# PEER value sweep: gate tiles made stationary, rows accumulated token-major in six PSUM banks, then transposed back for the residual

A Trainium2 kernel in raw Bass, reviewed for correctness before it was run.

## The reference

~~~python
import math
import jax, jax.numpy as jnp
from jax import lax
import numpy as np
D_MODEL = 1024
BATCH = 1
SEQ = 128
DEPTH = 2
DEC_BATCH = 1
DEC_SEQ = 256
PAST_LEN = 128
GRID_W = 64
ROPE_BASE = 10000.0
N_HEADS = 8
N_KV_HEADS = 2
GROUPS = N_HEADS // N_KV_HEADS
HEAD_DIM = 64
WINDOW = 128
BLOCK = 128
Q_DIM = N_HEADS * HEAD_DIM
KV_DIM = N_KV_HEADS * HEAD_DIM
POOL_SIZES = (2, 4, 8, 16)
N_POOL_GROUPS = len(POOL_SIZES)
POOL_DIM = D_MODEL // 2
POOL_GROUP_DIM = POOL_DIM // N_POOL_GROUPS
IN_DIM = Q_DIM + 2 * KV_DIM + POOL_DIM
MIX_OUT = Q_DIM + POOL_DIM
CONV_DIM = D_MODEL
CONV_WIDTH = 31
N_KEYS = 128
N_EXPERTS = N_KEYS * N_KEYS
PEER_HEADS = 8
PEER_QDIM = 256
PEER_HALF = PEER_QDIM // 2
PEER_TOPK = 16
PEER_CHUNK = 128
N_ATTN_LAYERS = (DEPTH + 1) // 2
N_CONV_LAYERS = DEPTH // 2
EPS = 1e-6
NEG = -1e30
kernel_name = "hybrid_prefix_diffusion_step"
def rms_norm(x, g):
    xf = x.astype(jnp.float32)
    y = xf * lax.rsqrt(jnp.mean(xf * xf, axis=-1, keepdims=True) + EPS)
    return (y * g.astype(jnp.float32)).astype(x.dtype)
def layer_norm(x, g, b):
    xf = x.astype(jnp.float32)
    mu = jnp.mean(xf, axis=-1, keepdims=True)
    var = jnp.mean(jnp.square(xf - mu), axis=-1, keepdims=True)
    y = (xf - mu) * lax.rsqrt(var + EPS)
    return (y * g.astype(jnp.float32) + b.astype(jnp.float32)).astype(x.dtype)
def adaln(cvec, w, b):
    m = jax.nn.silu(cvec) @ w + b
    return jnp.split(m[:, None, :], 6, axis=-1)
def modulate(h, shift, scale):
    return h * (1 + scale) + shift
def _rotate(x, ang):
    m = ang.shape[-1]
    cos = jnp.cos(ang)[:, None, :]
    sin = jnp.sin(ang)[:, None, :]
    x1, x2 = x[..., :m], x[..., m:]
    return jnp.concatenate([x1 * cos - x2 * sin, x2 * cos + x1 * sin], axis=-1)
def axial_rope(x):
    S = x.shape[1]
    n_rows = S // GRID_W
    rows = jnp.repeat(jnp.arange(n_rows, dtype=jnp.float32), GRID_W)
    cols = jnp.tile(jnp.arange(GRID_W, dtype=jnp.float32), n_rows)
    half = HEAD_DIM // 2
    quarter = half // 2
    freqs = ROPE_BASE ** (-jnp.arange(quarter, dtype=jnp.float32) / quarter)
    xf = x.astype(jnp.float32)
    xr = _rotate(xf[..., :half], rows[:, None] * freqs[None, :])
    xc = _rotate(xf[..., half:], cols[:, None] * freqs[None, :])
    return jnp.concatenate([xr, xc], axis=-1).astype(x.dtype)
def sink_softmax(logits, sink):
    sk = jnp.broadcast_to(sink.astype(jnp.float32).reshape(N_KV_HEADS, GROUPS)[None, :, :, None, None],
                          logits.shape[:-1] + (1,))
    p = jax.nn.softmax(jnp.concatenate([logits, sk], axis=-1), axis=-1)
    return p[..., :-1]
def context_attention(q, k, v, sink):
    B, S = q.shape[0], q.shape[1]
    nb = S // BLOCK
    scale = HEAD_DIM ** -0.5
    qb = q.reshape(B, nb, BLOCK, N_KV_HEADS, GROUPS, HEAD_DIM).transpose(1, 0, 2, 3, 4, 5)
    def blk(qn):
        s = jnp.einsum('bqkgd,bskd->bkgqs', qn, k).astype(jnp.float32) * scale
        p = sink_softmax(s, sink).astype(v.dtype)
        return jnp.einsum('bkgqs,bskd->bqkgd', p, v)
    o = lax.map(blk, qb)
    return o.transpose(1, 0, 2, 3, 4, 5).reshape(B, S, Q_DIM)
def latent_attention(q, k, v, ck, cv, sink):
    B, S = q.shape[0], q.shape[1]
    nb = S // BLOCK
    P = ck.shape[1]
    scale = HEAD_DIM ** -0.5
    qb = q.reshape(B, nb, BLOCK, N_KV_HEADS, GROUPS, HEAD_DIM).transpose(1, 0, 2, 3, 4, 5)
    pad = ((0, 0), (BLOCK, BLOCK), (0, 0), (0, 0))
    kp = jnp.pad(k, pad).reshape(B, nb + 2, BLOCK, N_KV_HEADS, HEAD_DIM)
    vp = jnp.pad(v, pad).reshape(B, nb + 2, BLOCK, N_KV_HEADS, HEAD_DIM)
    kw = jnp.concatenate([kp[:, :-2], kp[:, 1:-1], kp[:, 2:]], axis=2).transpose(1, 0, 2, 3, 4)
    vw = jnp.concatenate([vp[:, :-2], vp[:, 1:-1], vp[:, 2:]], axis=2).transpose(1, 0, 2, 3, 4)
    qpos = jnp.arange(nb)[:, None] * BLOCK + jnp.arange(BLOCK)[None, :]
    kpos = (jnp.arange(nb)[:, None] - 1) * BLOCK + jnp.arange(3 * BLOCK)[None, :]
    valid = ((jnp.abs(qpos[:, :, None] - kpos[:, None, :]) <= WINDOW)
             & (kpos >= 0)[:, None, :] & (kpos < S)[:, None, :])
    def blk(args):
        qn, kn, vn, mn = args
        s_ctx = jnp.einsum('bqkgd,bpkd->bkgqp', qn, ck).astype(jnp.float32) * scale
        s_loc = jnp.einsum('bqkgd,bskd->bkgqs', qn, kn).astype(jnp.float32) * scale
        s_loc = jnp.where(mn[None, None, None], s_loc, NEG)
        p = sink_softmax(jnp.concatenate([s_ctx, s_loc], axis=-1), sink).astype(vn.dtype)
        return (jnp.einsum('bkgqp,bpkd->bqkgd', p[..., :P], cv)
                + jnp.einsum('bkgqs,bskd->bqkgd', p[..., P:], vn))
    o = lax.map(blk, (qb, kw, vw, valid))
    return o.transpose(1, 0, 2, 3, 4, 5).reshape(B, S, Q_DIM)
def multiscale_pool(u, w_pool, pool_scale):
    B, S, _ = u.shape
    uf = u.astype(jnp.float32)
    cs = jnp.pad(lax.cumsum(uf, axis=1), ((0, 0), (1, 0), (0, 0)))
    t = jnp.arange(S)
    outs = []
    for g, w in enumerate(POOL_SIZES):
        lo = jnp.clip(t - w // 2, 0, S)
        hi = jnp.clip(t + (w - w // 2), 0, S)
        sl = slice(g * POOL_GROUP_DIM, (g + 1) * POOL_GROUP_DIM)
        csg = cs[:, :, sl]
        mean = (csg[:, hi] - csg[:, lo]) / (hi - lo).astype(jnp.float32)[None, :, None]
        outs.append(mean - uf[:, :, sl])
    pooled = jnp.stack(outs, axis=2).astype(u.dtype)
    mixed = jnp.einsum('bsgc,gcd->bsgd', pooled, w_pool).reshape(B, S, POOL_DIM)
    return mixed * pool_scale
def _split_in(proj):
    q = proj[..., :Q_DIM]
    k = proj[..., Q_DIM:Q_DIM + KV_DIM]
    v = proj[..., Q_DIM + KV_DIM:Q_DIM + 2 * KV_DIM]
    u = proj[..., Q_DIM + 2 * KV_DIM:]
    return q, k, v, u
def attn_pool_context(h, w_in, sink, w_pool, pool_scale, w_out):
    B, S, _ = h.shape
    q, k, v, u = _split_in(h @ w_in)
    q = q.reshape(B, S, N_HEADS, HEAD_DIM)
    k = k.reshape(B, S, N_KV_HEADS, HEAD_DIM)
    v = v.reshape(B, S, N_KV_HEADS, HEAD_DIM)
    att = context_attention(q, k, v, sink)
    pool = multiscale_pool(u, w_pool, pool_scale)
    out = jnp.concatenate([att, pool], axis=-1) @ w_out
    return out, k, v
def attn_pool_latent(h, ck, cv, w_in, sink, w_pool, pool_scale, w_out):
    B, S, _ = h.shape
    q, k, v, u = _split_in(h @ w_in)
    q = axial_rope(q.reshape(B, S, N_HEADS, HEAD_DIM))
    k = axial_rope(k.reshape(B, S, N_KV_HEADS, HEAD_DIM))
    v = v.reshape(B, S, N_KV_HEADS, HEAD_DIM)
    att = latent_attention(q, k, v, ck, cv, sink)
    pool = multiscale_pool(u, w_pool, pool_scale)
    return jnp.concatenate([att, pool], axis=-1) @ w_out
def conformer_conv(h, w1, b1, w_dw, b_dw, ln_g, ln_b, w2, b2):
    a = h @ w1 + b1
    a = a[..., :CONV_DIM] * jax.nn.sigmoid(a[..., CONV_DIM:])
    a = lax.conv_general_dilated(a, w_dw[:, None, :].astype(a.dtype), window_strides=(1,),
                                 padding=((CONV_WIDTH // 2, CONV_WIDTH // 2),),
                                 dimension_numbers=('NWC', 'WIO', 'NWC'),
                                 feature_group_count=CONV_DIM) + b_dw
    a = jax.nn.silu(layer_norm(a, ln_g, ln_b))
    return a @ w2 + b2
def peer(h, w_q, sub_keys, u_tab, v_tab):
    B, S, D = h.shape
    T = B * S
    x = h.reshape(T, D)
    q = (x @ w_q).reshape(T, PEER_HEADS, 2, PEER_HALF)
    s = jnp.einsum('thpc,hpnc->thpn', q, sub_keys).astype(jnp.float32)
    s1, i1 = lax.top_k(s[:, :, 0], PEER_TOPK)
    s2, i2 = lax.top_k(s[:, :, 1], PEER_TOPK)
    cand = (s1[..., :, None] + s2[..., None, :]).reshape(T, PEER_HEADS, PEER_TOPK * PEER_TOPK)
    cidx = (i1[..., :, None] * N_KEYS + i2[..., None, :]).reshape(T, PEER_HEADS, PEER_TOPK * PEER_TOPK)
    top_s, pos = lax.top_k(cand, PEER_TOPK)
    idx = jnp.take_along_axis(cidx, pos, axis=-1).reshape(T, PEER_HEADS * PEER_TOPK)
    g = jax.nn.softmax(top_s, axis=-1).reshape(T, PEER_HEADS * PEER_TOPK).astype(x.dtype)
    nc = T // PEER_CHUNK
    def chunk_fn(args):
        xc, ic, gc = args
        uc = jnp.take(u_tab, ic, axis=0)
        a = jnp.einsum('cd,ckd->ck', xc, uc)
        wgt = gc * jax.nn.gelu(a, approximate=False)
        vc = jnp.take(v_tab, ic, axis=0)
        return jnp.einsum('ck,ckd->cd', wgt, vc)
    y = lax.map(chunk_fn, (x.reshape(nc, PEER_CHUNK, D),
                           idx.reshape(nc, PEER_CHUNK, -1),
                           g.reshape(nc, PEER_CHUNK, -1)))
    return y.reshape(B, S, D)
def setup_inputs(seed: int = 0) -> dict:
    key = jax.random.key(seed)
    ks = iter(jax.random.split(key, 40))
    nrm = lambda shape, s=1.0: jax.random.normal(next(ks), shape, jnp.float32) * s
    D = D_MODEL
    L, LA, LC = DEPTH, N_ATTN_LAYERS, N_CONV_LAYERS
    return {
        'x_prompt': nrm((BATCH, SEQ, D)),
        'x_sample': nrm((DEC_BATCH, DEC_SEQ, D)),
        'c': nrm((DEC_BATCH, D)),
        'cache_k': nrm((DEC_BATCH, LA, PAST_LEN, N_KV_HEADS, HEAD_DIM)),
        'cache_v': nrm((DEC_BATCH, LA, PAST_LEN, N_KV_HEADS, HEAD_DIM)),
        'c_ctx': nrm((D,)),
        'mod_w': nrm((L, D, 6 * D), 0.5 * D ** -0.5),
        'mod_b': nrm((L, 6 * D), 0.02),
        'norm_mix_g': 1.0 + nrm((L, D), 0.1),
        'norm_ffn_g': 1.0 + nrm((L, D), 0.1),
        'w_in': nrm((LA, D, IN_DIM), D ** -0.5),
        'attn_sink': nrm((LA, N_HEADS)),
        'w_pool': nrm((LA, N_POOL_GROUPS, POOL_GROUP_DIM, POOL_GROUP_DIM), POOL_GROUP_DIM ** -0.5),
        'pool_scale': 1.0 + nrm((LA, POOL_DIM), 0.1),
        'w_out': nrm((LA, MIX_OUT, D), MIX_OUT ** -0.5),
        'conv_w1': nrm((LC, D, 2 * CONV_DIM), D ** -0.5),
        'conv_b1': nrm((LC, 2 * CONV_DIM), 0.02),
        'conv_dw': nrm((LC, CONV_WIDTH, CONV_DIM), CONV_WIDTH ** -0.5),
        'conv_dw_b': nrm((LC, CONV_DIM), 0.02),
        'conv_ln_g': 1.0 + nrm((LC, CONV_DIM), 0.1),
        'conv_ln_b': nrm((LC, CONV_DIM), 0.02),
        'conv_w2': nrm((LC, CONV_DIM, D), CONV_DIM ** -0.5),
        'conv_b2': nrm((LC, D), 0.02),
        'peer_wq': nrm((L, D, PEER_HEADS * PEER_QDIM), D ** -0.5),
        'peer_keys': nrm((L, PEER_HEADS, 2, N_KEYS, PEER_HALF), PEER_HALF ** -0.5),
        'peer_u': nrm((L, N_EXPERTS, D), D ** -0.5),
        'peer_v': nrm((L, N_EXPERTS, D), 1.0),
        'final_norm_g': 1.0 + nrm((D,), 0.1),
    }
def reference(x_prompt, x_sample, c, cache_k, cache_v, c_ctx, mod_w, mod_b, norm_mix_g, norm_ffn_g,
              w_in, attn_sink, w_pool, pool_scale, w_out, conv_w1, conv_b1, conv_dw, conv_dw_b,
              conv_ln_g, conv_ln_b, conv_w2, conv_b2, peer_wq, peer_keys, peer_u, peer_v, final_norm_g):
    xp = x_prompt
    xs = x_sample
    new_k = []
    new_v = []
    for l in range(DEPTH):
        j = l // 2
        mp = adaln(c_ctx[None, :], mod_w[l], mod_b[l])
        ms = adaln(c, mod_w[l], mod_b[l])
        hp = modulate(rms_norm(xp, norm_mix_g[l]), mp[0], mp[1])
        hs = modulate(rms_norm(xs, norm_mix_g[l]), ms[0], ms[1])
        if l % 2 == 0:
            op, kc, vc = attn_pool_context(hp, w_in[j], attn_sink[j], w_pool[j], pool_scale[j], w_out[j])
            os_ = attn_pool_latent(hs, cache_k[:, j], cache_v[:, j], w_in[j], attn_sink[j],
                                   w_pool[j], pool_scale[j], w_out[j])
            new_k.append(kc)
            new_v.append(vc)
        else:
            op = conformer_conv(hp, conv_w1[j], conv_b1[j], conv_dw[j], conv_dw_b[j],
                                conv_ln_g[j], conv_ln_b[j], conv_w2[j], conv_b2[j])
            os_ = conformer_conv(hs, conv_w1[j], conv_b1[j], conv_dw[j], conv_dw_b[j],
                                 conv_ln_g[j], conv_ln_b[j], conv_w2[j], conv_b2[j])
        xp = xp + mp[2] * op
        xs = xs + ms[2] * os_
        hp = modulate(rms_norm(xp, norm_ffn_g[l]), mp[3], mp[4])
        hs = modulate(rms_norm(xs, norm_ffn_g[l]), ms[3], ms[4])
        xp = xp + mp[5] * peer(hp, peer_wq[l], peer_keys[l], peer_u[l], peer_v[l])
        xs = xs + ms[5] * peer(hs, peer_wq[l], peer_keys[l], peer_u[l], peer_v[l])
    y_prompt = rms_norm(xp, final_norm_g)
    y_sample = rms_norm(xs, final_norm_g)
    state_k = jnp.stack(new_k, axis=1)
    state_v = jnp.stack(new_v, axis=1)
    return (y_prompt, y_sample, state_k, state_v)
_drawn_inputs = setup_inputs
def setup_inputs(seed=0):
    import zlib
    import numpy as np
    out = dict(_drawn_inputs(seed))
    spreads = {}
    factors = {'attn_sink': 6.1,
     'conv_b1': 4.651,
     'conv_dw_b': 3.775,
     'conv_ln_b': 4.989,
     'conv_b2': 3.75}
    for name, (base, spread) in spreads.items():
        noise = np.random.default_rng([zlib.crc32(name.encode()), seed]).standard_normal(out[name].shape)
        drawn = base * np.exp(spread * noise) if base else spread * noise
        out[name] = __import__('jax').numpy.asarray(drawn.astype(out[name].dtype))
    for name, factor in factors.items():
        out[name] = (out[name] * factor).astype(out[name].dtype)
    return out
~~~

## The kernel before

This version passed the check below.

Parts that the change does not touch are left out, as marked.

~~~python
from contextlib import ExitStack
import concourse.bass as bass
from concourse import mybir
import numpy as np
ALU = mybir.AluOpType
ACT = mybir.ActivationFunctionType
AX = mybir.AxisListType
F32 = mybir.dt.float32
F32R = mybir.dt.float32r
BF16 = mybir.dt.bfloat16
U32 = mybir.dt.uint32
P = 128
D = 1024
KC = D // P
CTX = 128
LAT = 256
T = CTX + LAT
NT = T // P
DEPTH = 2
EPS = 1e-6
NEG = -1e30
GRID_W = 64
HEAD_DIM = 64
N_HEADS = 8
PAIRS = N_HEADS // 2
SCALE = HEAD_DIM ** -0.5
WINDOW = 128
PAST = 128
ROW = CTX + 2 * (PAST + LAT)
POOL_SIZES = (2, 4, 8, 16)
NG = len(POOL_SIZES)
PAD = max(POOL_SIZES) // 2
POOL_W = PAD + CTX + PAD + LAT + PAD
CONV_WIDTH = 31
CPAD = CONV_WIDTH // 2
CONV_IN = CPAD + CTX + CPAD + LAT + CPAD
CONV_OUT = CONV_IN - 2 * CPAD
CONV_DVE = 6
N_KEYS = 128
PEER_HEADS = 8
HS = 2 * PEER_HEADS
TOPK = 16
LOWEST = -3.0e38
TOK = 4
CHUNK = 32
NCHUNK = T // CHUNK
GBLOCKS = T // TOK
TAIL = 4
UBLOCKS = N_KEYS - GBLOCKS - TAIL
QUAD = 4
HEAD = 2 * QUAD * CHUNK
HOTS = 4
SETS = CHUNK // TOK
WORK = 16600
RING = 4
LEAD = 2
MOD_BLOCKS = DEPTH * 6 * KC
SUM_BLOCKS = MOD_BLOCKS - KC
MSLOTS = 4
MOD_EARLY = 4 * KC
MOD_FIRST = KC
LATE_MODS = MOD_EARLY - 12
MOD_ROUNDS = (SUM_BLOCKS - MOD_EARLY) // MSLOTS
SEGMENTS = [("in", 10), ("out", 8), ("wq0", HS), ("u0", N_KEYS), ("v0", N_KEYS),
# ... lines 65 to 71 left out
BLOCKS = _m
AHEAD = 10 + LEAD
SEGS = ((0, 0, CTX), (1, CTX, LAT))
def since(engine, semaphore, count):
    if isinstance(count, int) and count <= 0:
        return
    engine.wait_ge(semaphore, count)
def rounds(engine, count, body, peel=False):
    if peel:
        body(0)
# ... lines 82 to 110 left out
def build(nc, io):
    ctx = ExitStack()
    with ctx:
        def sb(name, shape, dt=F32):
            return ctx.enter_context(nc.sbuf_tensor(name, shape, dt))
        def sem(name):
            return ctx.enter_context(nc.semaphore(name))
# ... lines 118 to 149 left out
        ps = ctx.enter_context(nc.psum_tensor("ps", [P, 8, 512], F32))
        PROJ = 0
        ACC = 2
# ... lines 153 to 158 left out
        place = [0]
        def region(*shape, at=None):
            if at is not None:
                place[0] = at
# ... lines 163 to 179 left out
        v_at = place[0]
        v_nat = region(NT, P)
        u_pad = region(NG, POOL_W)
        sums_at = place[0]
# ... lines 184 to 193 left out
        shift_rows = work[0:2, sums_at + 5 * D:sums_at + 6 * D]
        assert qk_at + 3 * D <= v_at and sums_at + 6 * D <= place[0]
        a_pad = region(KC, CONV_IN, at=0)
        conv = region(KC, CONV_OUT)
        conv_sq = region(KC, CONV_OUT)
        glu = region(2, 2, T)
        odd = region(2, CONV_OUT)
        stage = region(2, N_KEYS, CHUNK, at=0)
        s_all = region(NT, HS, N_KEYS, at=0)
        vals = region(NT, HS, TOPK)
        key_us = region(NT, HS, TOPK)
        key_f = region(HS // 2, TOPK)
        pos_u = region(3, P // 2)
        pos_f = region(2, P // 2)
        top = region(P // 2)
        after_topk = place[0]
        sel = region(4, NT, P, at=max(after_topk, 2 * N_KEYS * CHUNK))
        gsum = region(2, NT * PEER_HEADS)
        col_key = region(2, T)
        col_g = region(3, T)
        col_b = region(T // 2).bitcast(BF16)
        after_cols = place[0]
        cand = hf[:, :, :].rearrange("p k t -> p (k t)")[:, 0:PEER_HEADS // 2 * TOPK * TOPK].rearrange(
            "p (h a b) -> p h a b", a=TOPK, b=TOPK)
        g_in = region(2, NCHUNK, QUAD * CHUNK, at=after_cols)
        wf = region(2, T)
        a_in = region(4, T, at=2 * N_KEYS * CHUNK)
        small_loaded = sem("small_loaded")
        keys_loaded = sem("keys_loaded")
        first_loaded = sem("first_loaded")
        c_loaded = sem("c_loaded")
        mod_raw = [sem(f"mod_raw{j}") for j in range(MSLOTS)]
        raw_ready = [sem(f"raw_ready{j}") for j in range(RING)]
        consts_ready = sem("consts_ready")
        pads_ready = sem("pads_ready")
        iota_ready = sem("iota_ready")
        c_ready = sem("c_ready")
        shift_loaded = [sem(f"shift_loaded{k}") for k in range(KC)]
        shift_summed = sem("shift_summed")
        shift_copied = sem("shift_copied")
        shift_done = sem("shift_done")
        mod_summed = sem("mod_summed")
        mod_ready = sem("mod_ready")
        scales_ready = sem("scales_ready")
        hi_ready = sem("hi_ready")
        lo_ready = sem("lo_ready")
        block_done = sem("block_done")
        proj_taken = sem("proj_taken")
        sq_ready = sem("sq_ready")
        stat_ready = sem("stat_ready")
        var_ready = sem("var_ready")
        std_ready = sem("std_ready")
        z_ready = sem("z_ready")
        hi_part = sem("hi_part")
        operand_ready = sem("operand_ready")
# ... lines 249 to 259 left out
        pt_done = sem("pt_done")
        pt_copied = sem("pt_copied")
        att_done = sem("att_done")
        att_taken = sem("att_taken")
        window_done = sem("window_done")
        pooled_ready = sem("pooled_ready")
        mixed_done = sem("mixed_done")
        mixed_taken = sem("mixed_taken")
        state_out = sem("state_out")
        s_done = sem("s_done")
        s_taken = sem("s_taken")
        a_stored = [sem(f"a_stored{j}") for j in range(4)]
        top_ready = sem("top_ready")
        exp_done = sem("exp_done")
        sel_ready = sem("sel_ready")
        cols_done = sem("cols_done")
        hot_ready = sem("hot_ready")
        g_done = sem("g_done")
        g_taken = sem("g_taken")
        g_begun = [sem(f"g_begun{j}") for j in range(2)]
        g_stored = [sem(f"g_stored{j}") for j in range(2)]
        a_loaded = [sem(f"a_loaded{j}") for j in range(4)]
        g_loaded = [sem(f"g_loaded{j}") for j in range(2)]
        w_ready = sem("w_ready")
        whi_ready = sem("whi_ready")
        wlo_ready = sem("wlo_ready")
        y_done = sem("y_done")
        x_ready = sem("x_ready")
        glu_out = sem("glu_out")
        tap_done = sem("tap_done")
        conv_ready = sem("conv_ready")
        diag_ready = sem("diag_ready")
        diag_used = sem("diag_used")
        conv_done = sem("conv_done")
        conv_taken = sem("conv_taken")
        mean_done = sem("mean_done")
        centred = sem("centred")
        csq_ready = sem("csq_ready")
        out_ready = sem("out_ready")
        out_stored = sem("out_stored")
        a_dram = nc.dram_tensor("a_dram", (N_KEYS, P, T), F32).ap()
        g_dram = nc.dram_tensor("g_dram", (NCHUNK, P, N_KEYS * CHUNK), F32).ap()
        g_quads = g_dram.rearrange("c p (q i t) -> p q c (i t)", i=QUAD, t=CHUNK)
        def one(ap, n):
            return ap[bass.ds(n, 1)].rearrange("a p n -> (a p) n")
        def mod_col(layer, part, k, group):
            return mod[:, (layer * 6 + part) * KC + k, group:group + 1]
        NORMS = [(l, w) for l in range(DEPTH) for w in range(2)]
        small = [
            (sink[:, :], io["sink"]), (pool_scale[:, :], io["pool_scale"]),
            (b1[:, :], io["b1"]), (dw[:, :, :], io["dw"]), (cvecs[:, :, :], io["cvecs"]),
            (turn[:, :], io["c_turn"]), (cos, io["c_cos"]), (sin, io["c_sin"]),
            (mask, io["c_mask"]), (inv, io["c_inv"]), (w_pool, io["w_pool"]), (cache_k, io["cache_k"]),
            (cache_v, io["cache_v"]),
        ]
        block = ctx.enter_context(nc.Block())
        @block.sync
        def _(sp):
# ... lines 318 to 323 left out
            def load(name, n, m_mod):
                sp.dma_start(raw[:, m_mod % RING, :], one(io[name], n)).then_inc(raw_ready[m_mod % RING], 16)
            def stream(name, first, count, body):
                m0 = M0[name] + first
                if count == body:
                    for j in range(body):
                        sp.wait_ge(lo_ready, m0 + j - RING + 1)
                        load(name, first + j, m0 + j)
                    return
                with sp.Fori(0, count // body) as i:
# ... lines 334 to 368 left out
            for layer in range(DEPTH):
# ... lines 370 to 395 left out
                def beside(i, j, more):
                    sp.wait_ge(lo_ready, i * 8 + (v0 + j + 1))
                    if more or j < 8 - RING:
                        load(name, i * 8 + (j + RING), v0 + j)
# ... lines 400 to 435 left out
        def _(pool):
# ... lines 437 to 440 left out
            def low(m, j):
                pool.wait_ge(hi_ready, m + 1)
                nc.gpsimd.tensor_tensor(w_lo[:, j % RING, :], raw[:, j % RING, :],
                                        w_hi[:, j % RING, :].bitcast(F32), ALU.subtract).then_inc(lo_ready, 1)
            for m in range(AHEAD):
                low(m, m)
            pool.wait_ge(small_loaded, 16 * len(small))
            pool.wait_ge(proj_taken, R0["in"] + 9)
            steps = [0]
            def settle(ins):
# ... lines 451 to 476 left out
        def _(act):
# ... lines 478 to 482 left out
            def high(i, step, m, wait_free=True):
                count = i * (16 * step // RING) + 16 * (m // RING + 1)
                act.wait_ge(raw_ready[m % RING], count)
                if wait_free:
                    act.wait_ge(block_done, i * step + (m - RING + 1))
                nc.scalar.activation(w_hi[:, m % RING, :], raw[:, m % RING, :], ACT.Copy).then_inc(hi_ready, 1)
            def ahead(i, step, m):
                if m + LEAD < BLOCKS:
                    high(i, step, m + LEAD, wait_free=m + LEAD >= RING)
            def projected(i, step, m):
                act.wait_ge(block_done, i * step + (m + 1))
            def conditioning(n):
                act.wait_ge(c_loaded, 16 * n)
# ... lines 496 to 509 left out
            def normalise(n):
                root(T)
                if n == 0:
                    for m in range(LEAD):
                        high(0, 0, m, wait_free=False)
                    act.wait_ge(shift_summed, 1)
                    nc.scalar.activation(shift_rows, ps[0:2, ACC + 2:ACC + 4, :].rearrange("p a b -> p (a b)"),
                                         ACT.Copy).then_inc(shift_copied, 1)
                if n == 2 * DEPTH:
                    return
# ... lines 520 to 526 left out
            def high_operand(k):
                nc.scalar.activation(h_hi[:, k, :], hf[:, k, :], ACT.Copy).then_inc(hi_part, 1)
            def gated(name, layer, part):
                m0 = M0[name]
                act.wait_ge(mod_ready, [MOD_EARLY - 2 * KC, SUM_BLOCKS][layer] // MSLOTS)
                with act.Fori(0, 2) as i:
                    for j in range(4):
                        ahead(i, 4, m0 + j)
                        projected(i, 4, m0 + j)
                        for g, start, n in SEGS:
# ... lines 537 to 539 left out
                            last = nc.scalar.activation(
                                hf[:, bass.ds(k, 1), start:start + n],
                                ps[:, PROJ + (R0[name] + j) % 2, start:start + n].unsqueeze(1), ACT.Identity,
                                scale=mod[:, col, g:g + 1].rearrange("p a b -> p (a b)"), bias=bias)
                        last.then_inc(proj_taken, 1)
            def attention():
                act.wait_ge(small_loaded, 16 * len(small))
# ... lines 547 to 558 left out
                for c in range(10):
# ... lines 560 to 574 left out
                    else:
                        last = nc.scalar.activation(hf[:, 0, :], src[:, 0:T], ACT.Copy)
                    last.then_inc(proj_taken, 1)
                act.wait_ge(v_done, 1)
                nc.scalar.activation(v_nat.rearrange("p n d -> p (n d)"), ps[:, PROJ, 0:T], ACT.Copy).then_inc(v_taken, 1)
                act.wait_ge(v_taken, 1)
                act.dma_start(io["state_k"], qk[:, 4, 0:CTX]).then_inc(state_out, 16)
                act.dma_start(io["state_v"], v_nat[:, 0, :]).then_inc(state_out, 16)
                def transposed(n):
# ... lines 584 to 587 left out
                    nc.scalar.activation(first, ps[:, 6, :], ACT.Copy)
                    nc.scalar.activation(rest, ps[:, 7, 0:ROW - 512], ACT.Copy).then_inc(pt_copied, 1)
                def pair(c):
                    act.wait_ge(att_done, 2 * c + 2)
                    nc.scalar.activation(hf[:, c, :], ps[:, PROJ + c % 2, 0:T], ACT.Copy).then_inc(att_taken, 1)
                    act.wait_ge(att_taken, c + 1)
                    high_operand(c)
# ... lines 595 to 611 left out
            def convolution():
                def gates(i):
                    for j in range(4):
# ... lines 615 to 618 left out
                        if j % 2 == 0:
                            since(act, glu_out, i * 2)
                            nc.scalar.activation(glu[:, s, 0, :], src, ACT.Sigmoid,
                                                 bias=b1[:, bass.ds(i * 2 + (KC + s), 1)]).then_inc(proj_taken, 1)
                        else:
                            nc.scalar.activation(glu[:, s, 1, :], src, ACT.Identity,
                                                 bias=b1[:, bass.ds(i * 2 + s, 1)]).then_inc(proj_taken, 1)
                rounds(act, 4, gates, peel=True)
                for c in range(KC - CONV_DVE):
# ... lines 628 to 652 left out
            def scores(layer):
# ... lines 654 to 658 left out
                def queries(i):
                    def query(j):
# ... lines 661 to 664 left out
                        nc.scalar.activation(ga[:, j, :], ps[:, PROJ + (r0 + j) % 2, 0:T],
                                             ACT.Copy).then_inc(proj_taken, 1)
                    def take(j):
                        act.wait_ge(s_done, i * 4 + (layer * HS + j + 1))
                        nc.scalar.activation(
                            s_all[:, :, bass.ds(i * 4 + j, 1), :].rearrange("p n a k -> p n (a k)"),
                            ps[:, ACC + j, 0:T].rearrange("p (n k) -> p n k", n=NT), ACT.Copy).then_inc(s_taken, 1)
                    query(0)
                    query(1)
# ... lines 674 to 680 left out
            def gelu(layer, i, step, m, r, count):
                j = count % 4
                projected(i, step, m)
                since(act, a_stored[j], i * (4 * step) + 16 * (layer * N_KEYS // 4 + count // 4))
                nc.scalar.activation(ga[:, j, :], ps[:, PROJ + r % 2, 0:T], ACT.Gelu).then_inc(proj_taken, 1)
                act.wait_ge(proj_taken, i * step + (r + 1))
                act.dma_start(one(a_dram, i * step + count), ga[:, j, :]).then_inc(a_stored[j], 16)
            def experts(layer):
                m0, r0 = M0[f"u{layer}"], R0[f"u{layer}"]
                def plain(i, first=0, count=4):
                    for j in range(first, first + count):
                        ahead(i, 4, m0 + j)
                        gelu(layer, i, 4, m0 + j, r0 + j, j)
                rounds(act, UBLOCKS // 4 - 1, plain, peel=layer == 0)
                plain(0, UBLOCKS - 4, 3)
# ... lines 696 to 698 left out
                def with_table(i):
                    for j in range(2 * SETS):
                        b = UBLOCKS + j
                        ahead(i, 2 * SETS, m0 + b)
                        gelu(layer, i, 2 * SETS, m0 + b, r0 + b, b)
                        s = j // SETS
                        if j % SETS == 0:
# ... lines 706 to 709 left out
                        nc.scalar.activation(
                            stage[:, s, :, tok:tok + TOK].rearrange("p k t -> p t k"),
                            ps[:, ACC + j % HOTS, :].rearrange("p (t k) -> p t k", k=N_KEYS), ACT.Copy).then_inc(g_taken, 1)
                        if j % SETS == SETS - 1:
                            act.wait_ge(g_taken, i * (2 * SETS) + (layer * GBLOCKS + j + 1))
                            flat = stage[:, s].rearrange("p k t -> p (k t)")
                            chunk = one(g_dram, i * 2 + s)
                            act.dma_start(chunk[:, 0:HEAD], flat[:, 0:HEAD]).then_inc(g_begun[s], 16)
                            act.dma_start(chunk[:, HEAD:], flat[:, HEAD:]).then_inc(g_stored[s], 16)
                rounds(act, GBLOCKS // (2 * SETS), with_table, peel=layer == 0)
                plain(0, UBLOCKS + GBLOCKS, TAIL)
                v0 = M0[f"v{layer}"]
                def sweep(i, j, more=True):
                    act.wait_ge(block_done, i * 8 + (v0 + j - 1))
                    act.wait_ge(w_ready, i * 8 + (layer * N_KEYS + j + 1))
                    nc.scalar.activation(g_hi[:, j % 2, :], wf[:, j % 2, :], ACT.Copy).then_inc(whi_ready, 1)
                    if more:
                        high(i, 8, v0 + j + LEAD)
                if layer == 0:
                    for j in range(8):
                        sweep(0, j)
                    conditioning(2)
                with act.Fori(1 - layer, N_KEYS // 8 - 1) as i:
                    for j in range(8):
                        sweep(i, j)
                for j in range(8):
                    sweep(N_KEYS // 8 - 1, j, more=layer == 0 or j + LEAD < 8)
                for k in range(KC):
                    act.wait_ge(x_ready, layer * KC + k + 1)
                    nc.scalar.activation(hf[:, k, :], x[:, k, :], ACT.Square).then_inc(sq_ready, 1)
            for layer in range(DEPTH):
                normalise(2 * layer)
                [attention, convolution][layer]()
                normalise(2 * layer + 1)
                scores(layer)
                experts(layer)
            normalise(2 * DEPTH)
        @block.vector
        def _(dve):
            order = [0]
            def settle(ins):
                order[0] += 1
                ins.then_inc(dve_order, 1)
                dve.wait_ge(dve_order, order[0])
            tt = nc.vector.tensor_tensor
            ts = nc.vector.tensor_scalar
            stt = nc.vector.scalar_tensor_tensor
            def broad(ap, shape, *axes):
                for a in axes:
                    ap = ap.unsqueeze(a)
                return ap.broadcast_to(shape)
            nc.vector.memset(ones[:, :], 1.0).then_inc(consts_ready, 1)
            nc.vector.memset(u_pad, 0.0).then_inc(pads_ready, 1)
            dve.wait_ge(first_loaded, 5 * 16)
            def mod_group(i, step, block, k, g):
                if k == 0 and g == 0:
                    since(dve, mod_ready, i * (step // MSLOTS) + block // MSLOTS)
                if g == 0:
# ... lines 768 to 771 left out
            def mod_bias(i, step, block):
                dve.wait_ge(mod_summed, i * (2 * step) + (2 * (block + MSLOTS)))
                at = bass.ds(i * step + (block + KC), MSLOTS)
                tt(mod[:, at, :], sums[:, :, :], broad(mod_b[:, at], [P, MSLOTS, 2], 2), ALU.add).then_inc(mod_ready, 1)
            def mod_four(i):
                for k in range(MSLOTS):
# ... lines 778 to 780 left out
            def mod_scales(norms):
                for n in norms:
                    layer, which = NORMS[n]
                    at = (layer * 6 + 3 * which + 1) * KC
                    last = stt(scales[:, n], mod[:, at:at + KC, :], 1.0, broad(gains[:, n, :], [P, KC, 2], 2),
                               ALU.add, ALU.mult)
                last.then_inc(scales_ready, 1)
            parts = [0]
            def pipelined(first, second):
                for k in range(KC + 1):
                    if k < KC:
# ... lines 792 to 805 left out
            def normalise(n):
# ... lines 807 to 809 left out
                if n == 2 * DEPTH:
                    for k in range(KC):
                        stt(hf[:, k, :], x[:, k, :], gains[:, n, k:k + 1], r, ALU.mult, ALU.mult).then_inc(out_ready, 1)
                    return
                if n == 0:
# ... lines 815 to 843 left out
            def residual(name, k):
                dve.wait_ge(proj_taken, R0[name] + k + 1)
                settle(tt(x[:, k, :], x[:, k, :], hf[:, k, :], ALU.add))
                square(k)
# ... lines 848 to 911 left out
            def convolution():
                def product(i, s):
                    dve.wait_ge(proj_taken, i * 4 + (R0["w1"] + 2 * s + 2))
                    for g, start, n in SEGS:
                        at = CPAD * (g + 1) + start
                        last = tt(a_pad[:, bass.ds(i * 2 + s, 1), at:at + n],
                                  glu[:, s, 0:1, start:start + n], glu[:, s, 1:2, start:start + n], ALU.mult)
                    last.then_inc(glu_out, 1)
                def taps(k, first, end):
                    if first == 0:
                        dve.wait_ge(glu_out, k + 1)
# ... lines 923 to 962 left out
            def top_keys(layer):
# ... lines 964 to 1036 left out
                settle(nc.vector.reciprocal(gsum[:, 1, :], gsum[:, 0, :]))
                tt(e, e, broad(gsum[:, 1, :], [P, NT * PEER_HEADS, TOPK], 2), ALU.mult).then_inc(sel_ready, 1)
                dve.wait_ge(cols_done, layer + 1)
                for s in range(2):
# ... lines 1041 to 1062 left out
            def sweep(layer):
                base = layer * N_KEYS
                def eight(i, mods):
                    for j in range(8):
                        dve.wait_ge(a_loaded[j % 4], i * 32 + (16 * (base // 4 + j // 4 + 1)))
                        if j % 4 == 0:
                            dve.wait_ge(g_loaded[j // 4], i * 16 + 16 * (base // 8 + 1))
                        tt(wf[:, j % 2, :].rearrange("p (c t) -> p c t", t=CHUNK),
                           a_in[:, j % 4, :].rearrange("p (c t) -> p c t", t=CHUNK),
                           g_in[:, j // 4, :, (j % 4) * CHUNK:(j % 4 + 1) * CHUNK], ALU.mult).then_inc(w_ready, 1)
                        if mods:
                            mod_group(i, MSLOTS, MOD_EARLY - MSLOTS, j // 2, j % 2)
                        dve.wait_ge(whi_ready, i * 8 + (base + j + 1))
                        tt(g_lo[:, j % 2, :], wf[:, j % 2, :], g_hi[:, j % 2, :].bitcast(F32),
                           ALU.subtract).then_inc(wlo_ready, 1)
                    if mods:
                        mod_bias(i, MSLOTS, MOD_EARLY - MSLOTS)
                if layer == 0:
                    eight(0, False)
                    settle(nc.vector.memset(a_pad, 0.0))
                    dve.wait_ge(c_ready, 3)
                    for j in range(4):
                        dve.wait_ge(a_stored[j], 16 * (N_KEYS // 4))
                    with dve.Fori(1, MOD_ROUNDS + 1) as i:
                        eight(i, True)
                with dve.Fori(0 if layer else MOD_ROUNDS + 1, N_KEYS // 8) as i:
                    eight(i, False)
                if layer == 0:
                    dve.wait_ge(mod_ready, SUM_BLOCKS // MSLOTS)
                    at = (6 + 2) * KC
                    settle(tt(gb2[:, :, :], mod[:, at:at + KC, :], broad(cvecs[:, 3, :], [P, KC, 2], 2), ALU.mult))
                    mod_scales([2, 3])
                for k in range(KC):
                    if k < KC - 1:
                        dve.wait_ge(y_done, layer * (KC - 1) + k + 1)
                    else:
                        dve.wait_ge(block_done, M0[f"v{layer}"] + N_KEYS)
                    for g, start, n in SEGS:
                        cols = slice(start, start + n)
                        last = stt(x[:, k, cols], ps[:, (ACC + k) % 8, cols], mod_col(layer, 5, k, g), x[:, k, cols],
                                   ALU.mult, ALU.add)
                    last.then_inc(x_ready, 1)
                dve.wait_ge(x_ready, (layer + 1) * KC)
            for k in range(KC):
                square(k)
            for layer in range(DEPTH):
                normalise(2 * layer)
                [attention, convolution][layer]()
                normalise(2 * layer + 1)
                top_keys(layer)
                one_hots(layer)
                sweep(layer)
            normalise(2 * DEPTH)
        @block.tensor
        def _(pe):
            mm = nc.tensor.matmul
            pe.wait_ge(consts_ready, 1)
            operands = [0]
            def project(i, step, m, r, chunks=()):
                pe.wait_ge(lo_ready, i * step + (m + 1))
                if r >= 2:
                    pe.wait_ge(proj_taken, i * step + (r - 1))
                out, s = ps[:, PROJ + r % 2, 0:T], m % RING
                for n, k in enumerate(chunks or range(KC)):
                    if chunks:
                        operands[0] += 1
                        pe.wait_ge(operand_ready, operands[0])
                    cols = slice(k * P, (k + 1) * P)
                    mm(out, w_hi[:, s, cols], h_hi[:, k, :], start=n == 0, stop=False)
                    mm(out, w_hi[:, s, cols], h_lo[:, k, :], start=False, stop=False)
                    last = mm(out, w_lo[:, s, cols], h_hi[:, k, :], start=False, stop=n == KC - 1)
                last.then_inc(block_done, 1)
            def project_pair(m, r):
                pe.wait_ge(lo_ready, m + 2)
                if r >= 2:
                    pe.wait_ge(proj_taken, r)
                for k in range(KC):
                    operands[0] += 1
                    pe.wait_ge(operand_ready, operands[0])
                    cols = slice(k * P, (k + 1) * P)
                    for b in range(2):
                        out, s = ps[:, PROJ + (r + b) % 2, 0:T], (m + b) % RING
                        mm(out, w_hi[:, s, cols], h_hi[:, k, :], start=k == 0, stop=False)
                        mm(out, w_hi[:, s, cols], h_lo[:, k, :], start=False, stop=False)
                        last = mm(out, w_lo[:, s, cols], h_hi[:, k, :], start=False, stop=k == KC - 1)
                        if k == KC - 1:
                            last.then_inc(block_done, 1)
            def blocks(name, chunks=()):
                m, r = M0[name], R0[name]
# ... lines 1152 to 1166 left out
            def attention():
# ... lines 1168 to 1181 left out
                for c in range(2, 9):
                    project(0, 0, M0["in"] + c, R0["in"] + c)
                    if c == 5:
                        pe.wait_ge(small_loaded, 16 * len(small))
                        pe.wait_ge(proj_taken, R0["in"] + 5)
                        for q in range(5):
                            last = mm(ps[:, ACC + q // 2, (q % 2) * LAT:(q % 2 + 1) * LAT], turn[:, :],
# ... lines 1189 to 1194 left out
                def v_transposed():
                    pe.wait_ge(proj_taken, R0["in"] + 10)
                    for t in range(NT):
                        last = nc.tensor.transpose(ps[:, PROJ, t * P:(t + 1) * P], hf[:, 0, t * P:(t + 1) * P], ident[:, :])
# ... lines 1199 to 1224 left out
                def mix(g):
                    pe.wait_ge(pooled_ready, g + 1)
                    if g >= 1:
                        pe.wait_ge(mixed_taken, g)
                    mm(ps[:, PROJ + 1, 0:T], w_pool[:, g, :], pooled[:, g, :], start=True, stop=True).then_inc(mixed_done, 1)
                for n in range(N_HEADS):
                    if n == 1:
# ... lines 1232 to 1270 left out
            def scores(layer):
                m0, r0 = M0[f"wq{layer}"], R0[f"wq{layer}"]
                pe.wait_ge(keys_loaded, 16 * (layer + 1))
                def queries(i):
                    def score(j):
                        pe.wait_ge(proj_taken, i * 4 + (r0 + j + 1))
                        if j == 0:
                            since(pe, s_taken, i * 4 + layer * HS)
# ... lines 1279 to 1282 left out
                        last.then_inc(s_done, 1)
                    if isinstance(i, int) and i == 0:
                        project_pair(m0, r0)
                    else:
                        project(i, 4, m0, r0)
                        project(i, 4, m0 + 1, r0 + 1)
                        score(0)
                    for j in range(2, 4):
                        project(i, 4, m0 + j, r0 + j)
                        if isinstance(i, int) and i == 0 and j == 2:
                            score(0)
                        score(j - 1)
                    score(3)
                rounds(pe, HS // 4, queries, peel=True)
            def experts(layer):
                m0, r0 = M0[f"u{layer}"], R0[f"u{layer}"]
                with pe.Fori(0, UBLOCKS // 4) as i:
                    for j in range(4):
                        project(i, 4, m0 + j, r0 + j)
                pe.wait_ge(sel_ready, layer + 1)
                for a, s in enumerate((1, 2, 3)):
                    for t in range(NT):
                        last = nc.tensor.transpose(ps[:, ACC + a, t * P:(t + 1) * P], sel[:, s, t, :], ident[:, :])
                last.then_inc(cols_done, 1)
                def with_table(i):
                    for j in range(2 * SETS):
                        project(i, 2 * SETS, m0 + UBLOCKS + j, r0 + UBLOCKS + j)
                        b = j % HOTS
                        base = layer * GBLOCKS + j
                        pe.wait_ge(hot_ready, i * (2 * SETS) + (base + 1))
                        since(pe, g_taken, i * (2 * SETS) + (base - HOTS + 1))
                        for q in range(TOK):
                            for part in range(3):
                                last = mm(ps[:, ACC + b, q * P:(q + 1) * P], oh2[:, b, q, :], oh1[:, b, part, q, :],
                                          start=part == 0, stop=part == 2)
                        last.then_inc(g_done, 1)
                rounds(pe, GBLOCKS // (2 * SETS), with_table, peel=layer == 0)
                for j in range(UBLOCKS + GBLOCKS, N_KEYS):
                    project(0, 0, m0 + j, r0 + j)
                pe.wait_ge(g_taken, (layer + 1) * GBLOCKS)
                v0 = M0[f"v{layer}"]
                def block_of(i, j, first=False, final=False):
                    s, b = (v0 + j) % RING, j % 2
                    pe.wait_ge(lo_ready, i * 8 + (v0 + j + 1))
                    pe.wait_ge(wlo_ready, i * 8 + (layer * N_KEYS + j + 1))
                    for k in range(KC):
                        if first and k == KC - ACC:
                            pe.wait_ge(proj_taken, r0 + N_KEYS)
                        cols = slice(k * P, (k + 1) * P)
                        out = ps[:, (ACC + k) % 8, 0:T]
                        mm(out, w_hi[:, s, cols], g_hi[:, b, :], start=first, stop=False)
                        mm(out, w_lo[:, s, cols], g_hi[:, b, :], start=False, stop=False)
                        last = mm(out, w_hi[:, s, cols], g_lo[:, b, :], start=False, stop=final)
                        if final and k < KC - 1:
                            last.then_inc(y_done, 1)
                    last.then_inc(block_done, 1)
                for j in range(8):
                    block_of(0, j, first=j == 0)
                with pe.Fori(1, N_KEYS // 8 - 1) as i:
                    for j in range(8):
                        block_of(i, j)
                for j in range(8):
                    block_of(N_KEYS // 8 - 1, j, final=j == 7)
            def first_shift():
                pe.wait_ge(c_ready, 1)
                for k in range(KC):
                    pe.wait_ge(shift_loaded[k], 16)
                    for half in range(2):
                        last = mm(ps[0:2, ACC + 2 + half, :], cvec[:, k, :], shift_w[k][:, half * 512:(half + 1) * 512],
                                  start=k == 0, stop=k == KC - 1)
                last.then_inc(shift_summed, 1)
                pe.wait_ge(shift_copied, 1)
                for k in range(KC):
                    last = mm(ps[:, ACC + 1, 2 * k:2 * k + 2], shift_rows[:, k * P:(k + 1) * P], ident[0:2, 0:2],
                              start=True, stop=True)
                last.then_inc(shift_done, 1)
            for layer in range(DEPTH):
                column_sums(2 * layer)
                if layer == 0:
                    first_shift()
                [attention, convolution][layer]()
                column_sums(2 * layer + 1)
                scores(layer)
                experts(layer)
            column_sums(2 * DEPTH)
def laid_out(i):
    def chunks(w):
        rows, cols = w.shape
        return w.reshape(KC, P, cols // P, P).transpose(2, 1, 0, 3).reshape(cols // P, P, rows)
    def columns(v):
        return np.moveaxis(v.reshape(v.shape[:-1] + (KC, P)), -1, 0)
# ... lines 1374 to 1382 left out
    a = {
        "x": x.T.reshape(KC, P, T).transpose(1, 0, 2),
        "c": np.tile(np.stack([i["c_ctx"], i["c"][0]])[None], (P, 1, 1)),
        "mod_b": columns(i["mod_b"].reshape(DEPTH, 6, D)).reshape(P, MOD_BLOCKS),
        "gains": columns(gains),
        "sink": np.tile(i["attn_sink"][0][None, :], (P, 1)),
# ... lines 1389 to 1407 left out
OUTS = {"y": (P, KC, T), "state_k": (P, CTX), "state_v": (CTX, P)}
def kernel(**inputs):
# ... lines 1410 to 1413 left out
    io = {n: nc.dram_tensor(f"in_{n}", a.shape, mybir.dt.from_np(a.dtype), kind="ExternalInput").ap()
          for n, a in arrays.items()}
    for n, shape in OUTS.items():
        io[n] = nc.dram_tensor(f"out_{n}", shape, F32, kind="ExternalOutput").ap()
# ... lines 1418 to 1425 left out
~~~

## The change

The value sweep now keeps the 128-token gate tiles stationary and streams 512 columns of the value table per matmul. Each sweep block therefore takes 18 wide matmuls instead of 24 narrower ones. The token-major sums fill six banks, ScalarE and VectorE copy them into `y_rows`, and TensorE transposes them back to feature-major for the unchanged residual update. The two halves are handed over separately, so evacuating the first half overlaps the matmuls of the second.

~~~diff
--- before.py
+++ after.py
@@ -217,8 +217,10 @@
             "p (h a b) -> p h a b", a=TOPK, b=TOPK)
         g_in = region(2, NCHUNK, QUAD * CHUNK, at=after_cols)
         wf = region(2, T)
         a_in = region(4, T, at=2 * N_KEYS * CHUNK)
+        y_rows = region(NT, D, at=4096)
+        Y_BANK = (0, 1, ACC, ACC + 2, ACC + 4, ACC + 1, ACC + 3, ACC + 5)
         small_loaded = sem("small_loaded")
         keys_loaded = sem("keys_loaded")
         first_loaded = sem("first_loaded")
         c_loaded = sem("c_loaded")
@@ -283,8 +285,10 @@
         w_ready = sem("w_ready")
         whi_ready = sem("whi_ready")
         wlo_ready = sem("wlo_ready")
         y_done = sem("y_done")
+        y_taken = [sem(f"y_taken{h}") for h in range(2)]
+        y_turned = sem("y_turned")
         x_ready = sem("x_ready")
         glu_out = sem("glu_out")
         tap_done = sem("tap_done")
         conv_ready = sem("conv_ready")
@@ -733,8 +737,16 @@
                     for j in range(8):
                         sweep(i, j)
                 for j in range(8):
                     sweep(N_KEYS // 8 - 1, j, more=layer == 0 or j + LEAD < 8)
+                for half in range(2):
+                    if half == 0:
+                        act.wait_ge(y_done, layer + 1)
+                    else:
+                        act.wait_ge(block_done, v0 + N_KEYS)
+                    for t in (0, 2):
+                        nc.scalar.activation(y_rows[:, t, half * 512:(half + 1) * 512], ps[:, ACC + 2 * t + half, :],
+                                             ACT.Copy).then_inc(y_taken[half], 1)
                 for k in range(KC):
                     act.wait_ge(x_ready, layer * KC + k + 1)
                     nc.scalar.activation(hf[:, k, :], x[:, k, :], ACT.Square).then_inc(sq_ready, 1)
             for layer in range(DEPTH):
@@ -1091,16 +1103,20 @@
                     dve.wait_ge(mod_ready, SUM_BLOCKS // MSLOTS)
                     at = (6 + 2) * KC
                     settle(tt(gb2[:, :, :], mod[:, at:at + KC, :], broad(cvecs[:, 3, :], [P, KC, 2], 2), ALU.mult))
                     mod_scales([2, 3])
-                for k in range(KC):
-                    if k < KC - 1:
-                        dve.wait_ge(y_done, layer * (KC - 1) + k + 1)
+                for half in range(2):
+                    if half == 0:
+                        dve.wait_ge(y_done, layer + 1)
                     else:
                         dve.wait_ge(block_done, M0[f"v{layer}"] + N_KEYS)
+                    nc.vector.tensor_copy(y_rows[:, 1, half * 512:(half + 1) * 512],
+                                          ps[:, ACC + 2 + half, :]).then_inc(y_taken[half], 1)
+                for k in range(KC):
+                    dve.wait_ge(y_turned, layer * KC + k + 1)
                     for g, start, n in SEGS:
                         cols = slice(start, start + n)
-                        last = stt(x[:, k, cols], ps[:, (ACC + k) % 8, cols], mod_col(layer, 5, k, g), x[:, k, cols],
+                        last = stt(x[:, k, cols], ps[:, Y_BANK[k], cols], mod_col(layer, 5, k, g), x[:, k, cols],
                                    ALU.mult, ALU.add)
                     last.then_inc(x_ready, 1)
                 dve.wait_ge(x_ready, (layer + 1) * KC)
             for k in range(KC):
@@ -1324,26 +1340,35 @@
                 def block_of(i, j, first=False, final=False):
                     s, b = (v0 + j) % RING, j % 2
                     pe.wait_ge(lo_ready, i * 8 + (v0 + j + 1))
                     pe.wait_ge(wlo_ready, i * 8 + (layer * N_KEYS + j + 1))
-                    for k in range(KC):
-                        if first and k == KC - ACC:
-                            pe.wait_ge(proj_taken, r0 + N_KEYS)
-                        cols = slice(k * P, (k + 1) * P)
-                        out = ps[:, (ACC + k) % 8, 0:T]
-                        mm(out, w_hi[:, s, cols], g_hi[:, b, :], start=first, stop=False)
-                        mm(out, w_lo[:, s, cols], g_hi[:, b, :], start=False, stop=False)
-                        last = mm(out, w_hi[:, s, cols], g_lo[:, b, :], start=False, stop=final)
-                        if final and k < KC - 1:
+                    for half in range(2):
+                        cols = slice(half * 512, (half + 1) * 512)
+                        for t in range(NT):
+                            toks = slice(t * P, (t + 1) * P)
+                            out = ps[:, ACC + 2 * t + half, :]
+                            mm(out, g_hi[:, b, toks], w_hi[:, s, cols], start=first, stop=False)
+                            mm(out, g_hi[:, b, toks], w_lo[:, s, cols], start=False, stop=False)
+                            last = mm(out, g_lo[:, b, toks], w_hi[:, s, cols], start=False, stop=final)
+                        if final and half == 0:
                             last.then_inc(y_done, 1)
                     last.then_inc(block_done, 1)
+                def turned_back():
+                    pe.wait_ge(proj_taken, r0 + N_KEYS)
+                    for k in range(KC):
+                        pe.wait_ge(y_taken[k // 4], 3 * (layer + 1))
+                        for t in range(NT):
+                            last = nc.tensor.transpose(ps[:, Y_BANK[k], t * P:(t + 1) * P], y_rows[:, t, k * P:(k + 1) * P],
+                                                       ident[:, :])
+                        last.then_inc(y_turned, 1)
                 for j in range(8):
                     block_of(0, j, first=j == 0)
                 with pe.Fori(1, N_KEYS // 8 - 1) as i:
                     for j in range(8):
                         block_of(i, j)
                 for j in range(8):
                     block_of(N_KEYS // 8 - 1, j, final=j == 7)
+                turned_back()
             def first_shift():
                 pe.wait_ge(c_ready, 1)
                 for k in range(KC):
                     pe.wait_ge(shift_loaded[k], 16)
~~~

## The check

The check is the build for the chip, then a run in the instruction-level simulator with its race detector on. The run must end, and the outputs must be finite and agree with the reference within bounds. The ways it can end:

A. it passes
B. a data race: two accesses to the same memory (SBUF, PSUM or DRAM) that nothing orders, a PSUM bank conflict among them
C. a semaphore race: a wait that different increments can meet, or an increment or clear that is not ordered with a wait and can change what the wait sees
D. deadlock or hang: instructions wait on each other for ever, whether the build finds the cycle, the simulator stops, or the run times out
E. NaN or inf turns up in an output or on the way
F. wrong values: finite, but they differ from the reference by more than the check allows
G. a read of memory that was never written or still holds another tile's data, or an access out of bounds
H. the build refuses the kernel: no space, an operand or instruction that the hardware rules do not allow, or a check of the builder such as low-precision accumulation
I. the chip stops the program with an error

## The review, before the run

**Arithmetic and layout.** The old block computed `w[:, cols].T @ g`. The new one computes `g[:, toks].T @ w[:, cols]` with the same three hi/lo products. Each output is 128 × 512 fp32, exactly one bank, which is the limit in the Trainium skill's PSUM page. `ACC + 2 * t + half` covers banks 2 to 7 once each. `start=first` falls only on the first product of block 0 for each bank. ScalarE copies t = 0 and 2 and VectorE copies t = 1, from matching banks. The transposes return `[d, token]` in the layout `x` uses. Safe.

**SBUF.** `y_rows` spans words 4096 to 7168 of `work`.
- `a_pad` ends at 8 × 429 = 3432, so its zeroed borders survive.
- `a_in` starts at 8192, `g_in` at 11888 and `wf` at 14960, all clear.
- `stage[:, 1]` overlaps, but its DMAs out should finish before the table is loaded back and multiplied. That chain runs through `g_loaded`, `wlo_ready` and `y_done`.
- Later writers of `conv` and `s_all` follow the transposes through `y_turned` and `x_ready`.

**Semaphore counts.**
- `y_done` rises once per layer, and both waits ask for `layer + 1`.
- Each `y_taken[half]` gets two increments from ScalarE and one from VectorE, and `3 * (layer + 1)` needs all of them. Splitting by half stops one half standing in for the other.
- `y_turned` rises eight times per layer against `layer * KC + k + 1`.
- `block_done` still rises once per block.
- No cycle appears: both copies precede the waits on `y_turned` and `x_ready`.

**Banks inside the new code.** While half 1 writes 3, 5 and 7, the readers are on 2, 4 and 6. Transposes k = 0 to 3 use 0, 1, 2 and 4 after `y_taken[0]`; k = 4 to 7 use 6, 3, 5 and 7 after `y_taken[1]`. Banks 0 and 1 are covered by `pe.wait_ge(proj_taken, r0 + N_KEYS)`. The sweep itself no longer touches them, so moving that wait is sound. Banks 2 to 5 are free at the start through `g_taken`.

**Handover to the next norm: least trust.** After `turned_back()`, TensorE goes straight to `column_sums(2 * layer + 2)`. Its body is not shown. ScalarE publishes the squares one chunk at a time: `act.wait_ge(x_ready, layer * KC + k + 1)`, then `.then_inc(sq_ready, 1)`. If `column_sums` consumes them chunk by chunk, its first matmul is ordered only after VectorE's residual for k = 0.

The old residual read banks 2, 3, 4, 5, 6, 7, 0, 1 in that order. For the old kernel to be race-free with that wait, the sum bank must be the one read at k = 0, which is bank `ACC` = 2. `first_shift` supports this: right after `column_sums(0)` it uses `ACC + 1` to `ACC + 3` and leaves `ACC` alone.

The new order is `Y_BANK = (0, 1, ACC, ACC + 2, ...)`, so bank 2 is read at k = 2. Nothing makes TensorE wait for that read. `y_turned` runs from TensorE to VectorE, and `x_ready` for k = 0 covers bank 0 only.

Rough timing agrees. After `x_ready` for k = 0, ScalarE's 384-column square takes about 0.5 µs. VectorE first spends about 0.65 µs on the two PSUM-source operations of k = 1, and only then reads bank 2. The first column-sum matmul with `start` can overwrite chunk 2 of y before it is added to `x`, or meet the read in the same bank. A race detector would report it whatever the timing.

The suspicion closes if `column_sums` waits for all eight squares before its first matmul. The per-chunk increments make that unlikely. Reading bank `ACC` at k = 0 would restore the old order, with bank 0 or 1 taking the slot at k = 2.

**Numerics.** The same products are summed and the fp32 transposes follow a pattern already in use, so no new loss is expected.

Chances: A 0.25, B 0.63, C 0.03, D 0.02, E 0.01, F 0.03, G 0.01, H 0.02, I 0.00.

Forecast: B

## The result

The version failed with a data race.

~~~text
PsumBankConflict: PSUM bank conflict (core 0): PE WRITE(ps) and the earlier DVE READ(ps) both use PSUM bank 2, partitions 0-31, and nothing orders them: the earlier instruction is DVE instruction #2829 and engine PE is only synchronized with DVE instructions through #2825. Two engines may not access one 2048-byte PSUM bank within the same 32-partition quadrant at the same time, reads included and whether or not their bytes overlap (here partitions 0-127 on DVE and 0-127 on PE): the bank is one single-ported RAM per partition and the hardware does not arbitrate. On trn2 the NEFF runs to completion and NRT reports TRAINIUM_NC_ERROR_TYPE_PSUM_COLLISION (NRT_EXEC_COMPLETED_WITH_ERR, code 1004), a colliding read can return corrupted data and a colliding Activation or DVE write is mostly dropped; measured for every pairing of a PE write, an Activation read or write and a DVE read or write in one block, clean across quadrants and across banks. Order the two with a semaphore wait, or put them on different banks. (neuron-cc's scheduler fences such pairs, in a pass concourse does not run; Tile serializes the accesses to each PSUM bank.)
Prior Instruction I-7747 : DVE TensorScalarPtr out=[dt.float32@x_set+896:[[3072, 128], [1, 256]]] in=[dt.float32@ps_set+1152:[[4096, 128], [1, 256]], dt.float32@mod_set+85:[[192, 128], [1, 1]], dt.float32@x_set+896:[[3072, 128], [1, 256]]] op0=AluOpType.mult reverse0=False op1=AluOpType.add reverse1=False apply_transpose=False is_tensor_scalar_addr=False is_scalar_tensor_tensor=True is_tensor_tensor_scan=False negate_second_output=False  update:S[x_ready]++1
Current Instruction I-15113 :  PE Matmult wait:S[sq_ready]>=17 out=[dt.float32@ps_set+1024:[[4096, 128], [1, 384]]] in=[dt.float32@hf_set:[[3072, 128], [1, 384]], dt.float32@ones_set:[[128, 128], [1, 128]]] start_tensor_calc=True stop_tensor_calc=False tile_size=(128, 128) tile_position=(0, 0) 
~~~

## The repair

A later version passed the same check. Against the failing version:

~~~diff
--- before.py
+++ after.py
@@ -213,19 +213,19 @@
         col_g = region(3, T)
         col_b = region(T // 2).bitcast(BF16)
         after_cols = place[0]
         cand = hf[:, :, :].rearrange("p k t -> p (k t)")[:, 0:PEER_HEADS // 2 * TOPK * TOPK].rearrange(
             "p (h a b) -> p h a b", a=TOPK, b=TOPK)
         g_in = region(2, NCHUNK, QUAD * CHUNK, at=after_cols)
         wf = region(2, T)
         a_in = region(4, T, at=2 * N_KEYS * CHUNK)
         y_rows = region(NT, D, at=4096)
-        Y_BANK = (0, 1, ACC, ACC + 2, ACC + 4, ACC + 1, ACC + 3, ACC + 5)
+        Y_BANK = (ACC, 0, 1, ACC + 2, ACC + 4, ACC + 1, ACC + 3, ACC + 5)
         small_loaded = sem("small_loaded")
         keys_loaded = sem("keys_loaded")
         first_loaded = sem("first_loaded")
         c_loaded = sem("c_loaded")
         mod_raw = [sem(f"mod_raw{j}") for j in range(MSLOTS)]
         raw_ready = [sem(f"raw_ready{j}") for j in range(RING)]
         consts_ready = sem("consts_ready")
         pads_ready = sem("pads_ready")
         iota_ready = sem("iota_ready")
~~~

## Why

The fault lies in the new bank order `Y_BANK = (0, 1, ACC, ACC + 2, ACC + 4, ACC + 1, ACC + 3, ACC + 5)`. The residual reads `ps[:, Y_BANK[k], cols]`, so bank 2 (`ACC`) is now read at k = 2. The next norm writes bank 2 on an ordering that reaches only k = 0.

**The read.** The prior instruction is VectorE's residual operation.
- `x_set+896` is 2 × 384 + 128, which is chunk k = 2 at the start of the latent segment.
- `ps_set+1152` is 2 × 512 + 128, the same columns in bank 2.
- `mod_set+85` is 2 × 42 + 1. Column 42 is (0 × 6 + 5) × 8 + 2, so this is layer 0, part 5, k = 2, group 1.
- It is therefore the last operation of k = 2, the one that raises `x_ready` to 3.

**The write.** The current instruction is a TensorE matmul with `ones` and `hf` operands, `start_tensor_calc=True`, an output at `ps_set+1024` (bank 2) and the wait `S[sq_ready]>=17`. Each norm has eight squares. The two norms of layer 0 account for 1 to 16, so 17 is the first square of the third norm. This matches the first matmul of `column_sums(2)`, whose body is not shown.

**The chain between them.** ScalarE raises `sq_ready` to 17 after `act.wait_ge(x_ready, layer * KC + k + 1)` with layer 0 and k = 0, so after `x_ready` is 1. Of this layer's residual operations it proves only the two of k = 0. With two operations per chunk, the read #2829 is the second of k = 2, so #2825 is the second of k = 0. This agrees with "only synchronized with DVE instructions through #2825". The `y_turned` semaphore runs from TensorE to VectorE, so it cannot hold TensorE back.

The old kernel read `(ACC + k) % 8`, so bank 2 came at k = 0 and that single `x_ready` covered it. The change permuted the reads and left the handover one chunk deep.

**The repair.** It changes one line: `Y_BANK = (ACC, 0, 1, ACC + 2, ACC + 4, ACC + 1, ACC + 3, ACC + 5)`. Bank 2 is read at k = 0 again, so `sq_ready >= 17` implies the read is finished. This is a real ordering, not a silencing, and it covers the same handover after layer 1 in the same way.

It opens no new hazard in the transposes. k = 0 to 3 still use the set {0, 1, 2, 4}. Bank 2 held token tile 0 of half 0, and it is written only after `pe.wait_ge(y_taken[k // 4], 3 * (layer + 1))`. Banks 0 and 1 are still covered by `pe.wait_ge(proj_taken, r0 + N_KEYS)`. k = 4 to 7 are unchanged. The later version passed with this line alone, so the new matmul layout, `y_rows`, the `y_taken` and `y_turned` counts and the copies had no part in the failure.

**Not settled.** The message shown is for the handover after layer 0, so the same exposure after layer 1 is read from the code and was not shown by a run. The message lists the VectorE read as the earlier of the two. It reports missing order and does not show that a value went wrong. Having TensorE wait for all eight squares before its first sum should also work, at the cost of overlap (not run).

## On a chip

Yes, if the timing lets the two accesses meet: by the tool message and the Trainium skill's page "PSUM — Partial Sum Buffer", a TensorE write against a VectorE read in one bank and quadrant raises `PSUM_COLLISION` (status 1004), and the read can return wrong data. If the `start` matmul came wholly before the read, chunk 2 of the expert output would already be overwritten, which follows from the code. No chip run is shown, so how often it would strike is open.

## The review in hindsight

The review was right in letter, bank and mechanism. The deciding step was to ask which bank the hidden `column_sums` writes and to infer it from the old order: "the sum bank must be the one read at k = 0, which is bank `ACC` = 2". It then saw that "`x_ready` for k = 0 covers bank 0 only". It also proposed the fix that was made, reading bank `ACC` at k = 0.

The weak step is "Rough timing agrees". It compares ScalarE's square with VectorE's k = 1 operations. It leaves out that TensorE must first finish the remaining transposes in `turned_back()`, including the wait on `y_taken[1]`, before its first column-sum matmul. That can push the write later than the comparison suggests. The message lists the read as the earlier access. The forecast did not depend on the estimate, since the review rightly added that the detector reports the pair "whatever the timing".

## What to carry to other kernels

When a change permutes the order in which PSUM banks are drained, find the next writer of each bank and check which drain step its wait actually proves. A wait that reaches only step 0 of the drain does not cover the banks read at later steps, so an old order may carry a dependency that no line states. The next writer can sit in the following phase, outside the diff, and reach the wait through another engine.
